# A change to a kernel

A Trainium2 kernel in raw Bass. Each change is traced through the code before it is run; then its result is given, and at the end why.

## The inputs

From the reference program:

~~~python
D_MODEL = 1024
BATCH = 1
SEQ = 2048
DEPTH = 2
DEC_BATCH = 1
DEC_SEQ = 512
PAST_LEN = 128
N_MIXERS = 2
EPS = 1e-6
N_MEM = 256
MEM_HEADS = 4
MEM_HDIM = 64
MEM_WIDTH = MEM_HEADS * MEM_HDIM
MLA_HEADS = 12
QK_NOPE = 64
QK_ROPE = 32
QK_HEAD = QK_NOPE + QK_ROPE
V_HEAD = 64
Q_LORA = 384
KV_LORA = 256
MLA_WIDTH = MLA_HEADS * V_HEAD
ROPE_BASE = 10000.0
Q_BLOCK = 128
CHUNK = 128
SG_GROUPS = 8
SG_WIDTH = 768
SG_GDIM = SG_WIDTH // SG_GROUPS
BRANCH = MLA_WIDTH + MEM_WIDTH
IN_A = Q_LORA + KV_LORA + QK_ROPE + MEM_WIDTH + BRANCH
IN_B = 2 * SG_WIDTH + MEM_WIDTH + BRANCH
N_A = (DEPTH + 1) // 2
N_B = DEPTH // 2
kernel_name = 'hybrid_mla_sgu_memory_encoder'
_drawn_inputs = setup_inputs
def setup_inputs(seed: int = 0) -> dict:
    key = jax.random.key(seed)
    ks = jax.random.split(key, 22)
    f = jnp.float32
    def nrm(k, shape, scale):
        return jax.random.normal(k, shape, f) * scale
    def gain(k, shape):
        return 1.0 + 0.02 * jax.random.normal(k, shape, f)
    return {
        'x_prompt': nrm(ks[0], (BATCH, SEQ, D_MODEL), 1.0),
        'x_sample': nrm(ks[1], (DEC_BATCH, DEC_SEQ, D_MODEL), 1.0),
        'mem_prompt': nrm(ks[2], (BATCH, N_MEM, D_MODEL), 1.0),
        'mem_sample': nrm(ks[3], (DEC_BATCH, N_MEM, D_MODEL), 1.0),
        'ln_g': gain(ks[4], (DEPTH, D_MODEL)),
        'w_in_a': nrm(ks[5], (N_A, D_MODEL, IN_A), D_MODEL ** -0.5),
        'a_qlat_g': gain(ks[6], (N_A, Q_LORA)),
        'a_kvlat_g': gain(ks[7], (N_A, KV_LORA)),
        'a_w_uq': nrm(ks[8], (N_A, Q_LORA, MLA_HEADS * QK_HEAD), Q_LORA ** -0.5),
        'a_w_ukv': nrm(ks[9], (N_A, KV_LORA, MLA_HEADS * (QK_NOPE + V_HEAD)), KV_LORA ** -0.5),
        'a_q_norm_g': gain(ks[10], (N_A, QK_HEAD)),
        'a_k_norm_g': gain(ks[11], (N_A, QK_HEAD)),
        'w_in_b': nrm(ks[12], (N_B, D_MODEL, IN_B), D_MODEL ** -0.5),
        'b_v_norm_g': gain(ks[13], (N_B, SG_WIDTH)),
        'b_w_s': nrm(ks[14], (N_B, SG_GROUPS, CHUNK, CHUNK), CHUNK ** -0.5),
        'b_bias': 1.0 + 0.1 * jax.random.normal(ks[15], (N_B, SG_GROUPS, CHUNK), f),
        'mem_norm_g': gain(ks[16], (DEPTH, D_MODEL)),
        'w_mem_kv': nrm(ks[17], (DEPTH, D_MODEL, 2 * MEM_WIDTH), D_MODEL ** -0.5),
        'mem_q_norm_g': gain(ks[18], (DEPTH, MEM_HDIM)),
        'mem_k_norm_g': gain(ks[19], (DEPTH, MEM_HDIM)),
        'w_out': nrm(ks[20], (DEPTH, BRANCH, D_MODEL), BRANCH ** -0.5),
    }
def setup_inputs(seed=0):
    import zlib
    import numpy as np
    out = dict(_drawn_inputs(seed))
    spreads = {}
    factors = {'ln_g': 4.082,
     'a_qlat_g': 8.0,
     'a_kvlat_g': 8.0,
     'a_q_norm_g': 8.0,
     'a_k_norm_g': 8.0,
     'b_v_norm_g': 8.0,
     'mem_norm_g': 8.0,
     'mem_q_norm_g': 8.0,
     'mem_k_norm_g': 8.0}
    for name, (base, spread) in spreads.items():
        noise = np.random.default_rng([zlib.crc32(name.encode()), seed]).standard_normal(out[name].shape)
        drawn = base * np.exp(spread * noise) if base else spread * noise
        out[name] = __import__('jax').numpy.asarray(drawn.astype(out[name].dtype))
    for name, factor in factors.items():
        out[name] = (out[name] * factor).astype(out[name].dtype)
    return out
~~~

## The kernel

This version passes the check below. Parts that the changes do not touch are left out, as marked.

~~~python
from contextlib import ExitStack
import numpy as np
import concourse.bass as bass
from concourse import mybir
ALU = mybir.AluOpType
ACT = mybir.ActivationFunctionType
AX = mybir.AxisListType
F32 = mybir.dt.float32
F32R = mybir.dt.float32r
P = 128
D = 1024
KD = D // P
PROMPT, SAMPLE, MEM = 2048, 512, 256
TOK = PROMPT + SAMPLE
TILES = TOK // P
PT_TILES = PROMPT // P
MEM_TILES = 2 * MEM // P
EPS = 1e-6
QL, KVL, RP, NOPE, VH, NH = 384, 256, 32, 64, 64, 12
QK = NOPE + RP
LATK = (QL + KVL) // P
MH, MHD = 4, 64
MW = MH * MHD
MIX = 768
SGG, SGD = 8, 96
BLK = 512
def f32(ap):
    return ap.bitcast(F32)
# ... lines 29 to 46 left out
    def sb(self, name, shape, dt=F32):
        return self.ctx.enter_context(self.nc.sbuf_tensor(f"{self.name}_{name}", shape, dt))
# ... lines 49 to 53 left out
def after(eng, sem, value):
    if not isinstance(value, int) or value > 0:
        eng.wait_ge(sem, value)
# ... lines 57 to 60 left out
        self.loaded = [s.sem(f"w_loaded{n}") for n in range(self.SLOTS)]
# ... lines 62 to 74 left out
        at = n % self.slots * self.width
# ... lines 76 to 88 left out
        for name, rows, n in plan.parts:
# ... lines 90 to 105 left out
    def round_hi(self, act, a=0, b=None):
        for n, (name, k, _, _) in list(enumerate(self.plan.steps))[a:b]:
            act.wait_ge(self.plan.raw.loaded[n % self.plan.slots], self.plan.value[n])
            act.copy(self.hi[name][:, k, :], self.plan.slot(n)).then_inc(self.rounded, 1)
    def take_lo(self, dve, a=0, b=None):
        for n, (name, k, _, _) in list(enumerate(self.plan.steps))[a:b]:
            dve.wait_ge(self.rounded, n + 1)
            dve.tensor_tensor(self.lo[name][:, k, :], self.plan.slot(n), f32(self.hi[name][:, k, :]),
                              ALU.subtract).then_inc(self.split, 1)
# ... lines 115 to 117 left out
def product(pe, out, a_hi, a_lo, w_hi, w_lo, first, last):
    pe.matmul(out, a_hi, w_hi, start=first, stop=False)
    pe.matmul(out, a_hi, w_lo, start=False, stop=False)
    return pe.matmul(out, a_lo, w_hi, start=False, stop=last)
# ... lines 122 to 124 left out
        self.n, self.slot, self.half, self.known = j * 2 + a, a % 2, j + a // 2, isinstance(j, int)
    def within(self, tiles):
        return not self.known or 0 <= self.n < tiles
def run_tiles(eng, drain, step, peel=2):
# ... lines 129 to 135 left out
class NormTranspose:
    SLOTS = 3
    def __init__(self, s, K, order, gains, hT, banks, used, lean=False):
        self.K, self.order, self.gains, self.hT = K, order, gains, hT
        self.N = len(order)
        self.banks, self.used, self.lean = banks, used, lean
        self.at = {i: n for n, (i, _, _) in enumerate(order)}
# ... lines 143 to 150 left out
        self.g_in, self.sq, self.eps_in, self.rstd_in, self.xs_in, self.turned, self.hi_in, self.lo_in = (
            s.sem(n) for n in ("n_gains", "n_sq", "n_eps", "n_rstd_in", "n_xs_in", "n_turned", "n_hi_in",
                               "n_lo_in"))
# ... lines 154 to 161 stand in the diff
        for tile, rows in zip(self.g, self.gains):
            sp.dma_start(tile[:], rows.broadcast_to([P, D])).then_inc(self.g_in, 16)
# ... lines 164 to 173 left out
    def square(self, act, n):
        act.wait_ge(self.x_in[n % 2], (n // 2) * 16 + 16)
        after(act, self.sq, n)
        if self.lean:
            after(act, self.turned, (n - 1) * 2)
        out = self.xs[:, n % 2, :] if self.lean else self.junk[:]
        act.activation(out, self.x[:, n % 2, :], ACT.Square, scale=float(D) ** -0.5,
                       accum_out=self.ms[:, n % 2:n % 2 + 1]).then_inc(self.sq, 1)
# ... lines 182 to 204 left out
    def round_hi(self, act, n, half):
        act.wait_ge(self.turned, n * 2 + (half + 1))
        u = n % self.slots
        if half == 0:
            after(act, self.stored[u], (n // self.slots) * 16)
            after(act, self.used, self.products_before(n - self.slots + 1))
        act.copy(self.h[:, u, 0, half * BLK:(half + 1) * BLK], self.pt[half % self.banks][:]).then_inc(self.hi_in, 1)
    def take_lo(self, dve, n, half):
        hs = slice(half * BLK, (half + 1) * BLK)
        u = n % self.slots
        dve.wait_ge(self.hi_in, n * 2 + (half + 1))
        dve.tensor_tensor(self.h[:, u, 1, hs], self.pt[half % self.banks][:], f32(self.h[:, u, 0, hs]),
                          ALU.subtract).then_inc(self.lo_in, 1)
# ... lines 218 to 221 left out
def latents(nc, K, A, plan, following, order, gains, hT, latT, kpe_all):
    QW, KW = QL, KVL + RP
    with Space(nc, "lat") as s:
# ... lines 225 to 237 left out
        norm = NormTranspose(s, K, order, gains, hT, 2, mm)
# ... lines 239 to 243 left out
        with nc.Block() as block:
            @block.sync
            def _(sp):
# ... lines 247 to 266 left out
                for u in range(2):
# ... lines 268 to 279 stand in the diff
                        product(pe, a[:, 0, 0:QW], hh, hl, w.hi["wq"][:, k], w.lo["wq"][:, k],
                                k == 0, k == KD - 1)
# ... lines 282 to 284 left out
                def turn(i):
                    pe.wait_ge(normed, i + 1)
                    after(pe, lo_in, i)
                    for k in range(LATK):
                        m = pe.transpose(pt[:, k * P:(k + 1) * P], ln[:, i % 2, k * P:(k + 1) * P], K.ident[:])
                    m.then_inc(turned, 1)
# ... lines 291 to 301 stand in the diff
            @block.scalar
# ... lines 303 to 317 left out
                def round_hi(i):
                    act.wait_ge(turned, i + 1)
                    after(act, stored[i % 2], (i // 2) * 16)
                    act.copy(st[:, i % 2, 0, :], pt[:, 0:QL + KVL]).then_inc(hi_in, 1)
# ... lines 322 to 367 left out
                def take_lo(i):
                    dve.wait_ge(hi_in, i + 1)
                    dve.tensor_tensor(st[:, i % 2, 1, :], pt[:, 0:QL + KVL], f32(st[:, i % 2, 0, :]),
                                      ALU.subtract).then_inc(lo_in, 1)
# ... lines 372 to 385 left out
def heads(nc, K, A, plan, following, latT, kpe_all, qT, kT, vS):
    G, HPG = 3, 4
    H = RP // 2
    QW, NW = NH * QK, NH * NOPE
    KB = QW // P // G
    with Space(nc, "hd") as s:
# ... lines 392 to 409 left out
        ks = s.sb("ks", [P, NH, NOPE])
# ... lines 411 to 413 left out
        stq = s.sb("stq", [QK, G, HPG, 2, P], F32R)
        stk = s.sb("stk", [P, G, 2, KB, P], F32R)
# ... lines 416 to 418 left out
        tabs, made, gains, q_mm, kv_mm, q_sq, k_sq, q_red, k_red, q_mean, k_mean, q_rstd, k_rstd = (
            s.sem(n) for n in ("tabs", "made", "gains", "q_mm", "kv_mm", "q_sq", "k_sq", "q_red", "k_red",
                               "q_mean", "k_mean", "q_rstd", "k_rstd"))
        q_sc, k_sc, k_rope, q_m, q_rope, v_hi, v_lo, q_out, k_out = (
            s.sem(n) for n in ("q_sc", "k_sc", "k_rope", "q_m", "q_rope", "v_hi", "v_lo", "q_out", "k_out"))
        q_turned, k_turned, q_hi, k_hi, q_lo, k_lo = (
            s.sem(n) for n in ("q_turned", "k_turned", "q_hi", "k_hi", "q_lo", "k_lo"))
        lat_in = [s.sem(f"lat{u}") for u in range(2)]
        v_out = [s.sem(f"v_out{u}") for u in range(2)]
        q_st = [s.sem(f"q_st{c}") for c in range(G)]
        k_st = [s.sem(f"k_st{c}") for c in range(G)]
        TABLES, K_TABLES = 4, 9
        DRAIN = 2
        with nc.Block() as block:
            @block.sync
            def _(sp):
                def load_lat(t):
                    sp.dma_start(f32(lat[:, t.slot]), latT[bass.ds(t.n, 1)].rearrange(
# ... lines 437 to 451 stand in the diff
                                 ).then_inc(v_out[t.slot], 16)
# ... lines 453 to 475 left out
                for u in range(2):
# ... lines 477 to 483 stand in the diff
                    if c == 0:
# ... lines 485 to 541 left out
                def step(j, u):
                    queries(Tile(j, u), Tile(j, u, -2))
                    keys_values(Tile(j, u), Tile(j, u, -1))
                run_tiles(pe, DRAIN, step)
            @block.scalar
            def _(act):
                w.round_hi(act)
                def copy_q(t, c):
# ... lines 550 to 552 left out
                    after(act, q_st[c], t.n * 16)
                    act.activation(stq[:, c, :, 0], pt[1 - c % 2][0:QK], ACT.Copy,
# ... lines 555 to 561 stand in the diff
                    act.copy(vst[:, t.slot, :, 1, :], kv[:, :, NOPE:]).then_inc(v_hi, 1)
                def key_square(t):
                    act.wait_ge(kv_mm, t.n + 1)
# ... lines 565 to 646 left out
                def step(j, u):
                    t = Tile(j, u)
                    query_root(t)
                    query_rope(t)
                    key_root(t)
                    key_rope(t)
                run_tiles(pool, 0, step)
            @block.vector
            def _(dve):
# ... lines 656 to 658 left out
                def low_q(t, c):
                    dve.wait_ge(q_hi, t.n * G + (c + 1))
                    dve.scalar_tensor_tensor(stq[:, c, :, 1, :], pt[1 - c % 2][0:QK], gcol[:, 0:1],
                                             f32(stq[:, c, :, 0, :]), ALU.mult, ALU.subtract
                                             ).then_inc(q_lo, 1)
# ... lines 664 to 706 left out
                def step(j, u):
# ... lines 708 to 718 left out
                    if t1.within(TILES):
# ... lines 720 to 729 stand in the diff
    COUNT = NH * PARTS
    UNITS, ADDS, PIECES = 34, 29, 68
    LEAD = 22
    def __init__(self, n):
        self.n, self.head, self.part = n, n // self.PARTS, n % self.PARTS
# ... lines 735 to 737 left out
        self.slot, self.quad, self.kv = n % 2, n % 4, self.head % 2
        self.half, self.turn = n // 2, n // 4
# ... lines 740 to 751 left out
    head, rest = g // Chunk.UNITS, g % Chunk.UNITS
# ... lines 753 to 757 left out
def max_pieces(c, t):
    at = 2 * (c.g0 + t) + Chunk.LEAD
    head, rest = at // Chunk.PIECES, at % Chunk.PIECES
    ahead = Chunk(head * Chunk.PARTS + min(rest // 16, Chunk.PARTS - 1))
    return ahead, [at - ahead.mx0, at - ahead.mx0 + 1] if ahead.exists() else []
def attention(nc, K, qT, kT, vS, omix, sums_out):
# ... lines 764 to 769 stand in the diff
        v = s.sb("v", [P, 2, TILES, VR + 1], F32R)
# ... lines 771 to 781 left out
        half = s.sb("half", [VH, BLK])
# ... lines 783 to 793 left out
        q_load = [s.sem(f"q_load{u}") for u in range(4)]
        kh_load = [s.sem(f"kh_load{u}") for u in range(2)]
        kl_load = [s.sem(f"kl_load{u}") for u in range(2)]
        v_load = [s.sem(f"v_load{u}") for u in range(2)]
        row_in = [s.sem(f"row{u}") for u in range(2)]
# ... lines 799 to 804 stand in the diff
            return c.n > 0
        def free_of_sum(c, t):
# ... lines 807 to 809 left out
            return u.sum0 + max(at, 1)
        with nc.Block() as block:
# ... lines 812 to 824 stand in the diff
                                 ).then_inc(v_load[head % 2], 16)
# ... lines 826 to 876 left out
                for u in range(2):
                    n = 48 * (Chunk.COUNT) // 2 - (16 if u == 0 else 0)
                    sp.wait_ge(o_out[u], n + (16 if u != last.slot else 0))
            @block.tensor
            def _(pe):
                def scores(c, t):
# ... lines 883 to 889 stand in the diff
                        ks = slice((c.tile0 + 2 * t + b) * P, (c.tile0 + 2 * t + b + 1) * P)
                        pe.matmul(sc[g][:, b, :], kt[:, c.kv, 0, ks], qt[:, c.quad, 0, :], start=True,
# ... lines 892 to 896 left out
                    m.then_inc(scored, 1)
# ... lines 898 to 905 stand in the diff
                                  kt[0:QK, c.kv, 0, kb * BLK:(kb + 1) * BLK], start=True,
# ... lines 907 to 1043 left out
            def _(dve):
# ... lines 1045 to 1072 left out
                def step(c):
                    for t in range(c.pairs):
                        low_of(c, t)
                        if has_before(c) and t == 1:
                            halves(before(c, 1))
                        maxima(*max_pieces(c, t))
                run_chunks(dve, step)
# ... lines 1080 to 1087 stand in the diff
    return i, (u - back) % 2, not isinstance(i, int) or 0 <= i < TILES
# ... lines 1089 to 1091 left out
        self.rows = [x[n * per * P:(n + 1) * per * P, c0:c0 + width].rearrange("(k p) n -> p k n", p=P)
                     for n in range(KD // per)]
# ... lines 1094 to 1097 left out
def gate_memory(nc, K, plan, following, g_k, g_q, hT, first_row, omix, sgT, name, sums=None, inv_s=None):
    SC = float(MHD) ** -0.5
    TB = 2
    W = TB * P
    NB, FT = TILES // TB, D // P
    PAIRS = FT // 2
    with Space(nc, name) as s:
# ... lines 1105 to 1113 left out
        M = MemoryRows(s)
        h = s.sb("h", [P, 2, TB, 2, D], F32R)
        gk = s.sb("gk", [P, 1])
        kn = s.sb("kn", [P, MW])
        g = s.sb("g", [P, 1])
        sq = s.sb("sq", [P, MW])
# ... lines 1120 to 1127 stand in the diff
        inv = s.sb("inv", [P, MH])
        up = s.sb("up", [MHD, 2 * W])
        rows = s.sb("rows", [P, 2, NH * TOK // P]) if sums is not None else None
        gate = [s.ps(f"gate{u}", [P, 2, W]) for u in range(2)]
        q_ps = s.ps("q", [P, MW])
        s_ps = s.ps("s", [P, MH, MEM])
        p_ps = s.ps("p", [P, MH * 2, P])
        ot = s.ps("ot", [P, 2 * W])
        (g_in, q_mm, squared, red, mean_in, rstd_in, normed, turned, qh, ql, scored, top_in, ntop_in, exps,
         inv_in, pn_in, p_turned, ph, plo, valued, up_in, o_in, gate_mm, sg_in, rows_in, total_in, all_inv,
         inv_out) = (s.sem(n) for n in (
# ... lines 1139 to 1152 stand in the diff
        with nc.Block() as block:
# ... lines 1154 to 1202 left out
            def _(pe):
# ... lines 1204 to 1217 left out
                def turn_memory(i):
                    pe.wait_ge(k_normed, i + 1)
                    after(pe, k_lo, 4 * i)
                    for n in range(2):
                        m = pe.transpose(t_ps[:, n, :], kn[:, n * P:(n + 1) * P], K.ident[:])
                    m.then_inc(k_turned, 1)
                def q_of(i):
# ... lines 1225 to 1228 left out
                    for k in range(KD):
                        if i == 0 and k % 4 == 0:
                            w.ready(pe, "q", k // 4)
                        ks = slice(k * P, (k + 1) * P)
# ... lines 1233 to 1272 stand in the diff
                    after(pe, plo, i)
                    for n in range(MH * 2):
                        m = pe.transpose(p_ps[:, n, :], e[:, i % 2, n // 2, (n % 2) * P:(n % 2 + 1) * P],
                                         K.ident[:])
                    m.then_inc(p_turned, 1)
                def values(b, half):
# ... lines 1279 to 1282 left out
                    for n in range(2 * half, 2 * half + 2):
                        out = ot[:, (n % 2) * W:(n % 2 + 1) * W]
                        for c in range(2):
                            vt = M.v[:, group, c, n].rearrange("p a d -> p (a d)")
# ... lines 1287 to 1292 stand in the diff
                    gates(b, 0)
                    turn_q(i)
# ... lines 1295 to 1322 stand in the diff
                for i in range(TILES):
                    pool.wait_ge(mean_in, i + 1)
                    pool.tensor_tensor(rstd[:], mean[:], K.mhalf[:, 0:MH], ALU.pow).then_inc(rstd_in, 1)
            @block.scalar
            def _(act):
                def memory_parts(i):
# ... lines 1329 to 1331 left out
                    act.activation(sq[:], a[:, 0:MW], ACT.Square, scale=float(MHD) ** -0.5
                                   ).then_inc(k_sq, 1)
                    act.copy(M.v[:, i // 2, i % 2, :, 0, :],
# ... lines 1335 to 1356 stand in the diff
                    act.activation(sq[:], q_ps[:], ACT.Square, scale=float(MHD) ** -0.5
                                   ).then_inc(squared, 1)
# ... lines 1359 to 1365 stand in the diff
                    after(act, inv_in, i)
                    for n in range(MH):
                        act.activation(e[:, i % 2, n, :], s_ps[:, n, :], ACT.Exp, bias=ntop[:, n:n + 1],
                                       scale=SC, accum_out=total[:, n:n + 1]).then_inc(exps, 1)
# ... lines 1370 to 1373 left out
                def silu(b, pair):
                    m = b * PAIRS + pair
                    act.wait_ge(gate_mm, m + 1)
                    after(act, sg_out[m % 2], 16 * (m // 2))
                    act.activation(sg[:, m % 2, :], gate[m % 2][:].rearrange("p f t -> p (f t)"), ACT.Silu
                                   ).then_inc(sg_in, 1)
                def upper(b, half):
# ... lines 1381 to 1397 stand in the diff
                    upper(b, 1)
                    silu(b, 3)
                blocks(act, step)
            @block.vector
            def _(dve):
# ... lines 1403 to 1412 left out
                def memory_scale(i):
# ... lines 1414 to 1416 left out
                    dve.tensor_tensor(kn[:].rearrange("p (h n) -> p h n", h=MH),
                                      a[:, 0:MW].rearrange("p (h n) -> p h n", h=MH),
                                      rstd[:].rearrange("p (h o) -> p h o", o=1).broadcast_to(
# ... lines 1420 to 1436 stand in the diff
                w.take_lo(dve, 8, 9)
                for i in range(1, MEM_TILES):
                    memory_parts(i)
# ... lines 1440 to 1451 stand in the diff
                                      ALU.add).then_inc(red, 1)
                    dve.wait_ge(red, i + 1)
                    dve.tensor_scalar(mean[:], mean[:], EPS, 1.0, ALU.add, ALU.mult).then_inc(mean_in, 1)
                def norm_scale(i):
                    dve.wait_ge(rstd_in, i + 1)
                    after(dve, turned, i)
                    dve.tensor_tensor(qn[:].rearrange("p (h n) -> p h n", h=MH),
                                      q_ps[:].rearrange("p (h n) -> p h n", h=MH),
# ... lines 1460 to 1468 stand in the diff
                    dve.wait_ge(top_in, i + 1)
                    after(dve, exps, i * MH)
                    dve.tensor_scalar(ntop[:], top[:], -SC, None, ALU.mult).then_inc(ntop_in, 1)
                def divide(i):
                    dve.wait_ge(exps, i * MH + MH)
                    dve.reciprocal(inv[:], total[:]).then_inc(inv_in, 1)
                    dve.wait_ge(inv_in, i + 1)
                    for n in range(MH):
                        dve.tensor_scalar(e[:, i % 2, n, :], e[:, i % 2, n, :], inv[:, n:n + 1], None,
                                          ALU.mult).then_inc(pn_in, 1)
# ... lines 1479 to 1483 left out
                def halves(b, half):
# ... lines 1485 to 1503 stand in the diff
                blocks(dve, step)
def gated_output(nc, K, plan, following, omix, sgT, rows_of, rows_to, name, inv_s=None):
    DIV = MIX // P
    with Space(nc, name) as s:
# ... lines 1508 to 1522 left out
        with nc.Block() as block:
            @block.sync
            def _(sp):
                def load_o(i):
# ... lines 1527 to 1529 left out
                    if inv_s is not None:
                        for n in range(2):
                            rows = inv_s[:, ts].rearrange("(k e) (o t) -> e o k t", e=2, o=1)[n]
# ... lines 1533 to 1540 stand in the diff
                for i in range(TILES):
# ... lines 1542 to 1567 left out
            def _(act):
                def round_og(i):
                    act.wait_ge(mixed, i + 1)
# ... lines 1571 to 1579 stand in the diff
            def _(dve):
# ... lines 1581 to 1594 left out
                def add(i):
# ... lines 1596 to 1599 left out
                    dve.tensor_tensor(y[:, u, :], acc[u][:].rearrange("p c n -> p (c n)"), x[:, u, :],
# ... lines 1601 to 1609 stand in the diff
                    if i + 1 < TILES:
# ... lines 1611 to 1613 left out
def spatial(nc, K, A, plan, following, order, gains, hT, omix):
    G2, GR = SGG // 2, SGG // 2
    with Space(nc, "sg") as s:
# ... lines 1617 to 1625 left out
        v_hi = s.sb("v_hi", [P, SGG, 2, SGD], F32R)
        v_lo = s.sb("v_lo", [P, SGG, 2, SGD], F32R)
# ... lines 1628 to 1634 left out
        norm = NormTranspose(s, K, order, gains, hT, 1, mm, lean=True)
# ... lines 1636 to 1643 left out
        with nc.Block() as block:
# ... lines 1645 to 1688 left out
                def turn(i):
                    if here(i):
                        pe.wait_ge(o_in, (i // 2 + 1) * SGG)
                        after(pe, copied, i)
                        for k in range(MIX // P):
                            m = pe.transpose(pt[:, k * P:(k + 1) * P], uo[:, i % 4, k * P:(k + 1) * P], K.ident[:])
                        m.then_inc(turned, 1)
# ... lines 1696 to 1781 left out
            def _(dve):
# ... lines 1783 to 1802 left out
                def step(i):
# ... lines 1804 to 1812 left out
                    if here(i):
# ... lines 1814 to 1822 left out
                        dve.tensor_tensor(v_lo[:, :, n, :], parts, f32(v_hi[:, :, n, :]),
                                          ALU.subtract).then_inc(vl, 1)
                tiles(dve, step)
def build(nc, A):
    def scratch(name, shape):
# ... lines 1828 to 1835 stand in the diff
    inv_s = scratch("inv_s", [NH, TOK])
# ... lines 1837 to 1920 left out
    gq, gk = np.asarray(a_q_norm_g)[0], np.asarray(a_k_norm_g)[0]
# ... lines 1922 to 1953 left out
~~~

## The check

Each version is built for the chip and then run in the instruction-level simulator with its race detector on. The run must end, and the outputs must be finite and agree with the reference within bounds. A version can fail by a data race, a semaphore race, a deadlock, NaN or inf, wrong values, a read of memory that it has not written, or a refusal by the build. The simulator fills memory that was never written with NaN and refuses most reads of bytes that still belong to an earlier tile. The race detector takes semaphore waits and drains, with what follows from them, as order. Queue order serves between TensorE's matmuls and transposes, except in the row-tile case below; on another engine it does not order a compute instruction's write after an earlier compute instruction's read, whatever the distance. It also counts as data races, when nothing orders them, two engines on one PSUM bank and 32-partition quadrant, reads included; two matmuls from different row tiles of one tiling mode into one bank and quadrant; and two Pool instructions in which different Q7 cores both read or both write the same 16 partitions, the cores being counted from each operand's start partition. A wait on an engine's compute instruction covers its earlier compute instructions. Most reads of SBUF or PSUM bytes last written under another tensor's name are refused, padding included.

## Change 1, to the kernel above

~~~diff
--- before.py
+++ after.py
@@ -154,8 +154,7 @@
         self.x_in = [s.sem(f"n_x{u}") for u in range(2)]
         self.stored = [s.sem(f"n_stored{u}") for u in range(self.slots)]
     def between(self, a, b):
-        first = self.at[a] + 1 if a >= 0 else 0
-        return range(first, self.at[b] + 1 if b in self.at else self.N) if a < TILES - 1 else ()
+        return range(self.at[b], self.at[b + 1] if b + 1 < TILES else self.N) if 0 <= b < TILES else ()
     def products_before(self, n):
         return sum(1 for i, _, _ in self.order[:max(n, 0)] if i < TILES)
     def load_gains(self, sp):
@@ -268,12 +267,14 @@
                     sp.wait_ge(stored[u], 16 * TILES // 2)
             @block.tensor
             def _(pe):
-                def products(i):
+                def products(i, beside):
                     norm.ready(pe, i)
                     after(pe, normed, i - 1)
                     after(pe, kpe_in, i - 1)
                     a = acc[i % 2]
                     for k in range(KD):
+                        if beside and k in (2, 5):
+                            norm.turn(pe, beside[0], k // 5)
                         if i == 0:
                             w.ready(pe, "wkv", k)
                         hh, hl = (norm.part(i, n, k) for n in range(2))
@@ -291,11 +292,12 @@
                 for half in range(2):
                     norm.turn(pe, 0, half)
                 def step(i):
-                    for n in norm.between(i, i + 1):
+                    ahead = list(norm.between(i, i + 1))
+                    if ahead:
                         for half in range(2):
-                            norm.turn(pe, n, half)
+                            norm.turn(pe, ahead[0], half)
                     if here(i):
-                        products(i)
+                        products(i, ahead[1:])
                     if here(i - 1):
                         turn(i - 1)
                 steps(pe, step)
@@ -437,15 +439,12 @@
                         "o p a n -> (o p) a n")).then_inc(lat_in[t.slot], 16)
                 def store_q(t, c):
                     sp.wait_ge(q_lo, t.n * G + (c + 1))
-                    sp.dma_start(qT[c * HPG:(c + 1) * HPG, :, :, bass.ds(t.half * (2 * P) + t.slot * P, P)].rearrange(
-                        "h a d t -> d (h a) t"), f32(stq[:, c]).rearrange("d h a t -> d (h a) t")
-                        ).then_inc(q_st[c], 16)
+                    sp.dma_start(qT[bass.ds(t.n, 1), c].rearrange("o d h a t -> (o d) (h a t)"),
+                                 f32(stq[:, c]).rearrange("d h a t -> d (h a t)")).then_inc(q_st[c], 16)
                 def store_k(t, c):
                     sp.wait_ge(k_lo, t.n * G + (c + 1))
-                    for a in range(2):
-                        sp.dma_start(kT[a, c * KB * P:(c + 1) * KB * P, bass.ds(t.half * (2 * P) + t.slot * P, P)
-                                        ].rearrange("(b p) t -> p b t", p=P),
-                                     f32(stk[:, c, a])).then_inc(k_st[c], 16)
+                    sp.dma_start(kT[bass.ds(t.n, 1), c].rearrange("o p a b t -> (o p) (a b t)"),
+                                 f32(stk[:, c]).rearrange("p a b t -> p (a b t)")).then_inc(k_st[c], 16)
                 def store_v(t):
                     sp.wait_ge(v_lo, t.n + 1)
                     sp.dma_start(vS[bass.ds(t.n * P, P), :], f32(vst[:, t.slot]).rearrange("p h a n -> p (h a n)")
@@ -477,7 +476,7 @@
                     sp.wait_ge(v_out[u], 16 * TILES // 2)
                 for c in range(G):
                     sp.wait_ge(q_st[c], 16 * TILES)
-                    sp.wait_ge(k_st[c], 32 * TILES)
+                    sp.wait_ge(k_st[c], 16 * TILES)
             @block.tensor
             def _(pe):
                 def turn_k(t, c):
@@ -555,7 +554,7 @@
                                    scale=gcol[:, 0:1]).then_inc(q_hi, 1)
                 def copy_k(t, c):
                     act.wait_ge(k_turned, t.n * G + (c + 1))
-                    after(act, k_st[c], t.n * 32)
+                    after(act, k_st[c], t.n * 16)
                     act.copy(stk[:, c, 0, :], pt[c % 2][:, 0:KB]).then_inc(k_hi, 1)
                 def value_hi(t):
                     after(act, v_out[t.slot], t.half * 16)
@@ -720,10 +719,9 @@
                         low_q(t1, 0)
                         key_scale(t1)
                         low_q(t1, 1)
+                        low_q(t1, 2)
                     if t.within(TILES):
                         query_scale(t)
-                    if t1.within(TILES):
-                        low_q(t1, 2)
                 run_tiles(dve, DRAIN, step)
 class Chunk:
     PARTS = TOK // BLK
@@ -764,6 +762,7 @@
     SCALE = float(QK) ** -0.5
     VL, VR = VH, 2 * VH + 33
     ROW_LO, ROW_HI = VH, 96
+    HPG, KB, QT = 4, 3, BLK // P
     with Space(nc, "at") as s:
         kt = s.sb("kt", [QK + 1, 2, 2, TOK], F32R)
         qt = s.sb("qt", [QK + 1, 4, 2, BLK], F32R)
@@ -799,6 +798,13 @@
         o_out = [s.sem(f"o_out{u}") for u in range(2)]
         def loaded(c):
             return (c.head // 2 + 1) * 16
+        def key_pieces(head):
+            first, last = head * QK, (head + 1) * QK
+            for block in range(first // P, (last - 1) // P + 1):
+                a, b = max(first, block * P), min(last, (block + 1) * P)
+                yield a - first, block, a - block * P, b - a
+        def keys_loaded(c):
+            return 16 * sum(len(list(key_pieces(n))) for n in range(c.head % 2, c.head + 1, 2))
         def stored(c):
             return c.half * 48 - (16 if c.slot == 0 else 0)
         def has_before(c):
@@ -812,13 +818,17 @@
             @block.sync
             def _(sp):
                 def load_q(c):
-                    sp.dma_start(f32(qt[0:QK, c.quad]),
-                                 qT[c.head, :, :, c.part * BLK:(c.part + 1) * BLK].rearrange("a d t -> d a t")
-                                 ).then_inc(q_load[c.quad], 16)
+                    group, at = c.head // HPG, c.head % HPG
+                    for a in range(2):
+                        sp.dma_start(f32(qt[0:QK, c.quad, a]).rearrange("d (t n) -> d t n", n=P),
+                                     qT[c.part * QT:(c.part + 1) * QT, group, :, at, a].rearrange("t d n -> d t n")
+                                     ).then_inc(q_load[c.quad], 16)
                 def load_k(head):
                     for a, sem in ((0, kh_load), (1, kl_load)):
-                        sp.dma_start(f32(kt[0:QK, head % 2, a]), kT[a, head * QK:(head + 1) * QK, :]
-                                     ).then_inc(sem[head % 2], 16)
+                        for row0, block, p0, n in key_pieces(head):
+                            sp.dma_start(f32(kt[row0:row0 + n, head % 2, a]).rearrange("d (t n) -> d t n", n=P),
+                                         kT[:, block // KB, p0:p0 + n, a, block % KB].rearrange("t p n -> p t n")
+                                         ).then_inc(sem[head % 2], 16)
                 def load_v(head):
                     sp.dma_start(f32(v[:, head % 2, :, 0:2 * VH]),
                                  vS[:, head * (2 * VH):(head + 1) * (2 * VH)].rearrange("(t p) n -> p t n", p=P)
@@ -883,7 +893,7 @@
                     if t == 0:
                         pe.wait_ge(row_in[c.slot], c.half * 64 + 64)
                         if c.part == 0:
-                            pe.wait_ge(kl_load[c.kv], loaded(c))
+                            pe.wait_ge(kl_load[c.kv], keys_loaded(c))
                     g = (c.g0 + t) % 2
                     after(pe, p_lo, c.g0 + (t - 1))
                     for b in range(2):
@@ -898,8 +908,8 @@
                 def maximum(c, pieces):
                     for n in pieces:
                         if n == 0:
-                            pe.wait_ge(q_load[c.quad], c.turn * 16 + 16)
-                            pe.wait_ge(kh_load[c.kv], loaded(c))
+                            pe.wait_ge(q_load[c.quad], c.turn * 32 + 32)
+                            pe.wait_ge(kh_load[c.kv], keys_loaded(c))
                         after(pe, mx_in, c.mx0 + (n - 1))
                         qn, kb = (n, c.part) if c.sample else (n // 4, n % 4)
                         pe.matmul(mxp[n % 2][:], qt[0:QK, c.quad, 0, qn * P:(qn + 1) * P],
@@ -1080,8 +1090,8 @@
                 halves(Chunk(Chunk.COUNT - 1))
 class MemoryRows:
     def __init__(self, s):
-        self.k_hi = s.sb("mk_hi", [P, 2, 2, 2, MEM], F32R)
-        self.k_lo = s.sb("mk_lo", [P, 2, 2, 2, MEM], F32R)
+        self.k_hi = s.sb("mk_hi", [P, 2, MH, MEM], F32R)
+        self.k_lo = s.sb("mk_lo", [P, 2, MH, MEM], F32R)
         self.v = s.sb("mv", [P, 2, 2, MH, 2, MHD], F32R)
 def tile_back(j, u, back):
     i = j * 2 + (u - back)
@@ -1120,8 +1130,7 @@
         mean = s.sb("mean", [P, MH])
         rstd = s.sb("rstd", [P, MH])
         qn = s.sb("qn", [P, MW])
-        q_hi = s.sb("qT_hi", [P, 2, P], F32R)
-        q_lo = s.sb("qT_lo", [P, 2, P], F32R)
+        q_both = s.sb("qT_both", [P, MH, P], F32R)
         top = s.sb("top", [P, MH])
         ntop = s.sb("ntop", [P, MH])
         total = s.sb("total", [P, MH])
@@ -1139,14 +1148,16 @@
              "g_in", "q_mm", "squared", "red", "mean_in", "rstd_in", "normed", "turned", "qh", "ql", "scored",
              "top_in", "ntop_in", "exps", "inv_in", "pn_in", "p_turned", "ph", "plo", "valued", "up_in",
              "o_in", "gate_mm", "sg_in", "rows_in", "total_in", "all_inv", "inv_out"))
-        kv_mm, k_sq, k_red, k_mean, k_rstd, v_hi, v_lo, k_normed, k_turned, k_hi, k_lo, zeroed = (
+        kv_mm, k_sq, k_red, k_mean, k_rstd, v_hi, v_lo, k_normed, k_turned, k_hi, k_lo = (
             s.sem(n) for n in ("kv_mm", "k_sq", "k_red", "k_mean", "k_rstd", "v_hi", "v_lo", "k_normed",
-                               "k_turned", "k_hi", "k_lo", "zeroed"))
+                               "k_turned", "k_hi", "k_lo"))
         m_in = [s.sem(f"m{i}") for i in range(MEM_TILES)]
         h_in = [s.sem(f"h{u}") for u in range(2)]
         o_out = [s.sem(f"o_out{u}") for u in range(2)]
         sg_out = [s.sem(f"sg_out{u}") for u in range(2)]
         t_ps = ot[:, 0:2 * P].rearrange("p (n t) -> p n t", n=2)
+        def half_of(c):
+            return slice(c * MHD, (c + 1) * MHD)
         def blocks(eng, step):
             for b in range(NB):
                 step(b)
@@ -1233,40 +1244,38 @@
                         m = product(pe, q_ps[:], h[:, b % 2, n, 0, ks], h[:, b % 2, n, 1, ks],
                                     Spaced.of(w.hi["q"], k, MW), Spaced.of(w.lo["q"], k, MW), k == 0, k == KD - 1)
                     m.then_inc(q_mm, 1)
-                def gates(b, f):
+                def gates(b, f, ks=range(KD)):
                     m = b * PAIRS + f // 2
-                    if f % 2 == 0:
+                    if f % 2 == 0 and ks[0] == 0:
                         after(pe, sg_in, m - 1)
                         if m < 2:
                             pe.wait_ge(v_lo, m + 3)
                             pe.wait_ge(k_normed, m + 3)
                     fs = slice(f * P, (f + 1) * P)
-                    for k in range(KD):
+                    for k in ks:
                         if b == 0 and f == 0:
                             w.ready(pe, "g", k)
-                        ks = slice(k * P, (k + 1) * P)
+                        cs = slice(k * P, (k + 1) * P)
                         last = product(pe, gate[m % 2][:, f % 2, :], w.hi["g"][:, k, fs], w.lo["g"][:, k, fs],
-                                       h[:, b % 2, :, 0, ks], h[:, b % 2, :, 1, ks], k == 0, k == KD - 1)
-                    if f % 2 == 1:
+                                       h[:, b % 2, :, 0, cs], h[:, b % 2, :, 1, cs], k == 0, k == KD - 1)
+                    if f % 2 == 1 and ks[-1] == KD - 1:
                         last.then_inc(gate_mm, 1)
                 def turn_q(i):
                     pe.wait_ge(normed, i + 1)
                     if i == 0:
                         pe.wait_ge(k_lo, 4 * MEM_TILES)
-                    after(pe, ql, i)
+                    after(pe, ql, 2 * i)
                     after(pe, o_in, 2 * (i // TB))
                     for n in range(2):
                         m = pe.transpose(t_ps[:, n, :], qn[:, n * P:(n + 1) * P], K.ident[:])
                     m.then_inc(turned, 1)
                 def scores(i):
                     group = i // PT_TILES
-                    pe.wait_ge(ql, i + 1)
+                    pe.wait_ge(ql, 2 * i + 2)
                     after(pe, exps, i * MH)
-                    for n in range(2):
-                        out = s_ps[:, 2 * n:2 * n + 2, :].rearrange("p h m -> p (h m)")
-                        kh = M.k_hi[:, group, n].rearrange("p e m -> p (e m)")
-                        kl = M.k_lo[:, group, n].rearrange("p e m -> p (e m)")
-                        m = product(pe, out, q_hi[:, n, :], q_lo[:, n, :], kh, kl, True, True)
+                    for n in range(MH):
+                        pe.matmul(s_ps[:, n, :], q_both[:, n, :], M.k_hi[:, group, n, :], start=True, stop=False)
+                        m = pe.matmul(s_ps[:, n, :], q_both[:, n, :], M.k_lo[:, group, n, :], start=False, stop=True)
                     m.then_inc(scored, 1)
                 def turn_p(i):
                     pe.wait_ge(pn_in, i * MH + MH)
@@ -1287,6 +1296,21 @@
                             pe.matmul(out, vt, p_hi[:, 2 * n + c, :], start=c == 0, stop=False)
                             m = pe.matmul(out, vt, p_lo[:, 2 * n + c, :], start=False, stop=c == 1)
                     m.then_inc(valued, 1)
+                def rest(b):
+                    i = TB * b
+                    turn_q(i + 1)
+                    gates(b, 2)
+                    gates(b, 3)
+                    scores(i + 1)
+                    turn_p(i)
+                    gates(b, 4)
+                    gates(b, 5)
+                    turn_p(i + 1)
+                    gates(b, 6)
+                    values(b, 0)
+                    gates(b, 7, range(4))
+                    values(b, 1)
+                    gates(b, 7, range(4, KD))
                 def step(b):
                     i = TB * b
                     q_of(i)
@@ -1295,28 +1319,26 @@
                     q_of(i + 1)
                     scores(i)
                     gates(b, 1)
-                    turn_q(i + 1)
-                    gates(b, 2)
-                    scores(i + 1)
-                    turn_p(i)
-                    gates(b, 3)
-                    gates(b, 4)
-                    turn_p(i + 1)
-                    gates(b, 5)
-                    values(b, 0)
-                    gates(b, 6)
-                    values(b, 1)
-                    gates(b, 7)
+                    rest(b)
                 memory_kv(0)
-                for i in range(MEM_TILES - 1):
-                    memory_kv(i + 1)
-                    turn_memory(i)
-                turn_memory(MEM_TILES - 1)
-                blocks(pe, step)
+                memory_kv(1)
+                turn_memory(0)
+                memory_kv(2)
+                turn_memory(1)
+                memory_kv(3)
+                q_of(0)
+                turn_memory(2)
+                gates(0, 0)
+                turn_memory(3)
+                q_of(1)
+                turn_q(0)
+                gates(0, 1)
+                scores(0)
+                rest(0)
+                for b in range(1, NB):
+                    step(b)
             @block.gpsimd
             def _(pool):
-                pool.memset(f32(M.k_hi[:]), 0.0).then_inc(zeroed, 1)
-                pool.memset(f32(M.k_lo[:]), 0.0).then_inc(zeroed, 1)
                 for i in range(MEM_TILES):
                     pool.wait_ge(k_mean, i + 1)
                     pool.tensor_tensor(rstd[:], mean[:], K.mhalf[:, 0:MH], ALU.pow).then_inc(k_rstd, 1)
@@ -1335,22 +1357,19 @@
                              a[:, MW:].rearrange("p (h n) -> p h n", h=MH)).then_inc(v_hi, 1)
                 def memory_rows(i):
                     act.wait_ge(k_turned, i + 1)
-                    for n in range(2):
-                        for c in range(2):
-                            act.activation(
-                                M.k_hi[c * MHD:(c + 1) * MHD, i // 2, n, c, (i % 2) * P:(i % 2 + 1) * P],
-                                t_ps[c * MHD:(c + 1) * MHD, n, :], ACT.Copy,
-                                scale=gk[c * MHD:(c + 1) * MHD, 0:1]).then_inc(k_hi, 1)
+                    cs = slice((i % 2) * P, (i % 2 + 1) * P)
+                    for c in range(2):
+                        for to in (c, 1 - c):
+                            act.activation(M.k_hi[half_of(to), i // 2, c::2, cs], t_ps[half_of(c), :, :],
+                                           ACT.Copy, scale=gk[half_of(c), 0:1]).then_inc(k_hi, 1)
                 w.round_hi(act, 0, 7)
                 act.wait_ge(g_in, 32)
-                act.wait_ge(zeroed, 2)
                 memory_parts(0)
                 w.round_hi(act, 7, 9)
                 for i in range(1, MEM_TILES):
                     memory_parts(i)
                     memory_rows(i - 1)
                     w.round_hi(act, 7 + 2 * i, 9 + 2 * i if i < MEM_TILES - 1 else None)
-                memory_rows(MEM_TILES - 1)
                 def square(i):
                     act.wait_ge(q_mm, i + 1)
                     after(act, red, i)
@@ -1359,7 +1378,9 @@
                 def q_round(i):
                     act.wait_ge(turned, i + 1)
                     after(act, scored, i)
-                    act.activation(q_hi[:], t_ps[:], ACT.Copy, scale=g[:, 0:1]).then_inc(qh, 1)
+                    for c in range(2):
+                        act.activation(q_both[half_of(c), c::2, :], t_ps[half_of(c), :, :], ACT.Copy,
+                                       scale=g[half_of(c), 0:1]).then_inc(qh, 1)
                 def exp(i):
                     act.wait_ge(ntop_in, i + 1)
                     after(act, p_turned, i - 1)
@@ -1381,17 +1402,21 @@
                     act.wait_ge(valued, 2 * b + half + 1)
                     after(act, o_in, 2 * b + half)
                     act.copy(up[:], ot[MHD:2 * MHD, :]).then_inc(up_in, 1)
+                act.wait_ge(k_red, MEM_TILES)
+                square(0)
+                memory_rows(MEM_TILES - 1)
                 def step(b):
                     i = TB * b
-                    square(i)
+                    if b > 0:
+                        square(i)
                     q_round(i)
                     square(i + 1)
                     exp(i)
+                    q_round(i + 1)
                     silu(b, 0)
-                    q_round(i + 1)
+                    silu(b, 1)
+                    exp(i + 1)
                     p_round(i)
-                    exp(i + 1)
-                    silu(b, 1)
                     p_round(i + 1)
                     silu(b, 2)
                     upper(b, 0)
@@ -1420,17 +1445,15 @@
                                           [P, MH, MHD]), ALU.mult).then_inc(k_normed, 1)
                 def memory_rows(i):
                     dve.wait_ge(k_hi, 4 * i + 4)
-                    for n in range(2):
-                        for c in range(2):
-                            ps = slice(c * MHD, (c + 1) * MHD)
-                            cs = slice((i % 2) * P, (i % 2 + 1) * P)
-                            dve.scalar_tensor_tensor(
-                                M.k_lo[ps, i // 2, n, c, cs], t_ps[ps, n, :], gk[ps, 0:1],
-                                f32(M.k_hi[ps, i // 2, n, c, cs]), ALU.mult,
-                                ALU.subtract).then_inc(k_lo, 1)
+                    cs = slice((i % 2) * P, (i % 2 + 1) * P)
+                    for c in range(2):
+                        for to in range(2):
+                            dve.scalar_tensor_tensor(M.k_lo[half_of(to), i // 2, c::2, cs], t_ps[half_of(c), :, :],
+                                                     gk[half_of(c), 0:1],
+                                                     f32(M.k_hi[half_of(c), i // 2, c::2, cs]), ALU.mult,
+                                                     ALU.subtract).then_inc(k_lo, 1)
                 w.take_lo(dve, 0, 7)
                 dve.wait_ge(g_in, 32)
-                dve.wait_ge(zeroed, 2)
                 memory_parts(0)
                 w.take_lo(dve, 7, 8)
                 memory_scale(0)
@@ -1440,12 +1463,6 @@
                     memory_rows(i - 1)
                     memory_scale(i)
                     w.take_lo(dve, 7 + 2 * i, 9 + 2 * i if i < MEM_TILES - 1 else None)
-                memory_rows(MEM_TILES - 1)
-                if sums is not None:
-                    dve.wait_ge(rows_in, 16)
-                    dve.tensor_tensor(rows[:, 0], rows[:, 0], rows[:, 1], ALU.add).then_inc(total_in, 1)
-                    dve.wait_ge(total_in, 1)
-                    dve.reciprocal(rows[:, 0], rows[:, 0]).then_inc(all_inv, 1)
                 def norm(i):
                     dve.wait_ge(squared, i + 1)
                     dve.tensor_reduce(mean[:], sq[:].rearrange("p (h n) -> p h n", h=MH), AX.X,
@@ -1460,9 +1477,11 @@
                                       rstd[:].rearrange("p (h o) -> p h o", o=1).broadcast_to(
                                           [P, MH, MHD]), ALU.mult).then_inc(normed, 1)
                 def q_low(i):
-                    dve.wait_ge(qh, i + 1)
-                    dve.scalar_tensor_tensor(q_lo[:], t_ps[:], g[:, 0:1], f32(q_hi[:]), ALU.mult,
-                                             ALU.subtract).then_inc(ql, 1)
+                    for c in range(2):
+                        dve.wait_ge(qh, 2 * i + c + 1)
+                        dve.scalar_tensor_tensor(q_both[half_of(1 - c), c::2, :], t_ps[half_of(c), :, :],
+                                                 g[half_of(c), 0:1], f32(q_both[half_of(c), c::2, :]), ALU.mult,
+                                                 ALU.subtract).then_inc(ql, 1)
                 def maximum(i):
                     dve.wait_ge(scored, i + 1)
                     dve.tensor_reduce(top[:], s_ps[:], AX.X, ALU.max).then_inc(top_in, 1)
@@ -1485,19 +1504,28 @@
                     dve.wait_ge(up_in, 2 * b + half + 1)
                     after(dve, o_out[half], b * 16)
                     dve.tensor_tensor(ost[:, half, :], ot[0:MHD, :], up[:], ALU.add).then_inc(o_in, 1)
+                norm(0)
+                norm_scale(0)
+                memory_rows(MEM_TILES - 1)
+                if sums is not None:
+                    dve.wait_ge(rows_in, 16)
+                    dve.tensor_tensor(rows[:, 0], rows[:, 0], rows[:, 1], ALU.add).then_inc(total_in, 1)
+                    dve.wait_ge(total_in, 1)
+                    dve.reciprocal(rows[:, 0], rows[:, 0]).then_inc(all_inv, 1)
                 def step(b):
                     i = TB * b
-                    norm(i)
-                    norm_scale(i)
+                    if b > 0:
+                        norm(i)
+                        norm_scale(i)
                     q_low(i)
                     norm(i + 1)
+                    norm_scale(i + 1)
                     maximum(i)
-                    norm_scale(i + 1)
+                    q_low(i + 1)
                     divide(i)
-                    q_low(i + 1)
                     maximum(i + 1)
+                    divide(i + 1)
                     p_low(i)
-                    divide(i + 1)
                     p_low(i + 1)
                     halves(b, 0)
                     halves(b, 1)
@@ -1533,8 +1561,8 @@
                             sp.dma_start(r[n * VH:(n + 1) * VH, u], rows.broadcast_to([VH, DIV, P])
                                          ).then_inc(o_in[u], 16)
                 load_o(0)
+                load_o(1)
                 w.load_rest(sp)
-                load_o(1)
                 for u in range(2):
                     sp.dma_start(x[:, u, :], rows_of(u)).then_inc(x_in[u], 16)
                 w.load_following(sp)
@@ -1571,9 +1599,9 @@
                     after(act, mm, i - 1)
                     act.copy(og[:, i % 2, 0, :], full[:]).then_inc(hi_in, 1)
                 round_og(0)
-                w.round_hi(act, 0, 4)
+                w.round_hi(act, 0, 6)
                 round_og(1)
-                w.round_hi(act, 4)
+                w.round_hi(act, 6)
                 for i in range(2, TILES):
                     round_og(i)
             @block.vector
@@ -1601,9 +1629,9 @@
                                       ALU.add).then_inc(y_in, 1)
                 gated(0)
                 low(0)
-                w.take_lo(dve, 0, 4)
+                w.take_lo(dve, 0, 6)
                 gated(1)
-                w.take_lo(dve, 4)
+                w.take_lo(dve, 6)
                 low(1)
                 add(0)
                 for i in range(1, TILES):
@@ -1828,8 +1856,8 @@
         return nc.dram_tensor(name, shape, F32, kind="Internal").ap()
     hT = scratch("hT", [TILES + 2 * MEM_TILES, P, 2, D])
     latT = scratch("latT", [TILES, P, 2, QL + KVL])
-    qT = scratch("qT", [NH, 2, QK, TOK])
-    kT = scratch("kT", [2, NH * QK, TOK])
+    qT = scratch("qT", [TILES, 3, QK, 4, 2, P])
+    kT = scratch("kT", [TILES, 3, P, 2, 3, P])
     vS = scratch("vS", [TOK, NH * 2 * VH])
     omix = scratch("omix", [D, TOK])
     sums = scratch("sums", [2, NH, TOK])
~~~

### Trace

**Step 1. The hunks in order.**
- `between` is redefined (used by `latents` and other cut lines).
- `products(i, beside)` places `norm.turn` at k = 2 and 5.
- `store_q` and `store_k` use new layouts; `k_st` counts 16 per store.
- DVE `low_q(t1, 2)` moves ahead of `query_scale(t)`.
- `key_pieces` and `keys_loaded` are new; `load_q` becomes two DMAs, `load_k` several; waits change on `q_load`, `kh_load`, `kl_load`.
- `MemoryRows` becomes `[P, 2, MH, MEM]`; `q_both` replaces `q_hi` and `q_lo`; `zeroed` and its memsets go.
- `gates` takes a k range; PE, ACT and DVE orders change in `gate_memory`.
- `gated_output` shifts one load and a weight split from 4 to 6.
- `qT` and `kT` get new shapes.

**Step 2. `between`.** The old range is at[a]+1 to at[b] inclusive: extra rows, then tile b. The new one is at[b] to at[b+1]-1: tile b, then the extra rows after it. PE turns position 0 in its prologue, then at[1], and so on. Nothing is skipped if at[1] == 1 and each gap holds at most one row, since only `beside[0]` is turned. `order` is built in left-out lines, and the ACT and DVE callers are left out too; the printed lines show no mismatch.

**Step 3. Can a turn inside `products(i)` wait on itself?** Take n = at[i+1]+1. With two banks, half 0 needs bank 0 released by row n-1, which is tile i+1. Its `round_hi` waits `products_before(n-1-3+1)`, that is order[:at[i+1]-2], which excludes tile i whether or not a row lies between. So tile i+1 clears before `products(i)` ends. The memory row's own `round_hi` may wait for `products(i)`, but no turn inside `products(i)` needs that. k // 5 gives 0 and 1. The transposes fall between accumulating matmuls on `acc`, but clear bits only in their own `pt` bank.

**Step 4. Query scratch.** The store writes qT[t, c, d, h, a, n] from stq [96, 4, 2, 128]; both sides flatten (h a t) to 1024. The load for head 5, part 2 takes tiles 8..11, group 1, at 1, as [t, d, n] turned to [d, t, n], matching `d (t n)`. Two DMAs add 32 per turn, and `c.turn * 32 + 32` is the full total, which the Trainium skill's DMA page requires before data counts as landed.

**Step 5. Key scratch.** Old row c·384 + b·128 + p maps to block = row // 128, c = block // 3, b = block % 3. Head 0 is block 0, rows 0..95. Head 1 is block 0 from 96 (32 rows) plus block 1 from 0 (64). Head 2 is block 1 from 64 (64) plus block 2 (32). Head 3 is block 2 from 32 (96). Pieces run 1, 2, 2, 1. `keys_loaded` gives 16, 32, 48, 48 for heads 0..3, equal to what `load_k` has added on each parity. Last head 11: odd heads add 2+1+2+1+2+1 = 9 pieces, 144. Both printed waits use the new function. The store adds 16 per tile and c; the reuse wait is `t.n * 16` and the end wait 16·TILES, in agreement.

**Step 6. `low_q(t1, 2)` earlier.** It waits `q_hi`, from ACT `copy_q`, from PE's transpose. A cycle needs ACT's `copy_q`, with what stands ahead of it in ACT's queue, or that transpose, to depend on `query_scale(t)`. It reads t1's row, and bank `pt[1]` is released by `low_q(t1, 0)`, already ahead. The bodies of PE's `queries` and `keys_values` and ACT's step body are left out; no printed edge closes a cycle.

**Step 7. Memory keys.** For c, heads c and c+2 are `c::2`, and `t_ps[half_of(c), :, :]` holds heads 2n+c. Each c writes both halves, so every byte of `k_hi` and `k_lo` is written and the memsets are not missed. Increments stay four per tile, so `4 * i + 4`, `4 * i` and `4 * MEM_TILES` hold. DVE's SBUF tensor and scalar start in the same half, and its other input is PSUM; only the output shifts partitions.

**Step 8. `q_both`.** For head n, half n % 2 holds hi and the other lo, against the same k in both halves, so two matmuls sum all four terms. Each head's pair finishes before the next `start=True` in that bank. Could DVE at c=0 clash with ACT at c=1? DVE reads `t_ps` partitions 0..63 while ACT reads 64..127: other quadrants of the bank. In `q_both` half 1, DVE writes `0::2` and ACT `1::2`, disjoint. Reuse: ACT waits `scored` i, whose PE work waited `ql` 2i, and DVE follows `qh`. `turn_q` waits `ql` 2i too.

**Step 9. The prologue.** PE `gates(0, 0)` needs `v_lo` 3, `k_normed` 3 and all "g" weights. DVE reaches its last `take_lo` after `memory_scale(3)`, which needs `turn_memory(2)`, ahead of `gates(0, 0)` on PE. `turn_memory(3)` then has `k_normed` 4 and `k_lo` 12. ACT waits `k_red` 4 before `square(0)` overwrites `sq`. DVE `norm(0)` rewrites `mean` after `memory_scale(3)`, itself behind the pool's power through `rstd`. `turn_q(0)` waits `k_lo` 16, so `t_ps` is free; DVE reaches 16 after `norm_scale(0)`, with no need of `turn_q`.

**Step 10. Block loop, first trip.** ACT runs q_round(0), square(1), exp(0), q_round(1), silu 0, silu 1, exp(1), p_round(0). DVE runs q_low(0), norm(1), norm_scale(1), maximum(0), q_low(1), divide(0), maximum(1), divide(1), p_low(0). q_round(1) needs `turned` 2, from `turn_q(1)` at the head of `rest`, which has `normed` 2 and `ql` 2. silu 1 needs `gate_mm` 2, from `gates(0, 3)`, ahead of `scores(1)`. `turn_p(1)` needs `pn_in` 8 and `plo` 1; exp(1), then divide(1), then p_low(0) supply them. `gates(0, 6)` needs `sg_in` 2, silu 1. At b = 1, `gates(1, 0)` needs `sg_in` 3, silu(0, 2), which precedes `upper(0, 0)`. The last block repeats this.

**Step 11. Lost orders.** `p_low(0)` used to stand before `divide(1)`. Does the reciprocal now overwrite `inv` while `divide(0)`'s products read it? DVE order alone does not serve. But `maximum(1)` sits between and waits `top_in` 2 on its own reduce, issued after those products; that wait covers them. `total` is guarded by `after(act, inv_in, i)`; `e` slots by `p_turned` i-1; `ntop` by `exps`; `qn` by `turned`.

**Step 12. Split gate.** `gates(b, 7, range(4))` neither starts a wait nor increments; the second part begins at k=4 without `start` and increments `gate_mm`. `values(b, 1)` between them uses bank `ot`.

**Step 13. `gated_output`.** ACT splits 6 weights, then `round_og(1)`; DVE mirrors it with `gated(1)` after 6. SP's `load_o(1)` fills the second slot first, and no printed wait makes it depend on weights.

**Step 14. Weighing.** No fault follows from the printed lines. The riskiest new access is the second write to `inv`, closed by `dve.wait_ge(top_in, i + 1)`; the unseen part is `order` and the other callers of `between`, where a miss would hang. The forecast is a pass.

Verdict before the run: it passes the check (chance of passing: 82 in 100).

### Result

The version passed the check. It also gave the right result on a Trainium2 chip.

## Why change 1 passed

A near version deadlocked:

~~~text
DeadlockException: Deadlock detected!
simulate(): machine quiescent with 5 timeline(s) still parked — deadlock:
  The program has branches, so an instruction said to be still to come may never run.
  Core 0: PE is stuck at I-1664 (EventSemaphore, just before kernel.py:119): lat_n_lo_in (Sem130) is 54 and must be >= 56. Everything found on this core that adds to it has run; DVE I-2724 (TensorTensor, kernel.py:215) is the last in program order.
  Core 0: DVE is stuck at I-2741 (EventSemaphore, just before kernel.py:366): lat_rstd (Sem115) is 19 and must be >= 20. PL I-2386 (TensorTensor, kernel.py:349) would add 1, but comes 2 instructions after I-2383, where PL is stuck.
[cut]
~~~

From that version to this one:

~~~diff
--- before.py
+++ after.py
@@ -155,5 +155,5 @@
         self.stored = [s.sem(f"n_stored{u}") for u in range(self.slots)]
     def between(self, a, b):
-        return range(self.at[b], self.at[b + 1] if b + 1 in self.at else self.N) if 0 <= b < TILES else ()
+        return range(self.at[b], self.at[b + 1] if b + 1 < TILES else self.N) if 0 <= b < TILES else ()
     def products_before(self, n):
         return sum(1 for i, _, _ in self.order[:max(n, 0)] if i < TILES)
~~~

The easiest place to break is the last tile in `between`. `order` holds rows that are not tiles (`products_before` counts only `i < TILES`), and `hT` has 20 + 8 = 28 rows, and `self.at` must have a key 20: without one both versions' tests choose alike for every b, yet only one version deadlocked.

The near version tested `b + 1 in self.at`. At b = 19 the range then ended at the position of row 20, an extra row already passed, so `range(at[19], at[20])` was empty. PE's `step(18)` then turned nothing ahead, and `step(19)` still called `products(19)`.

The message fits. PE needs `lat_n_lo_in` 56, two halves of 28 rows, and finds 54, or 27 rows. Everything found that adds to it has run, so the last row's `take_lo` is not in DVE's program either; its caller is cut, so a use of `between` there is likely. DVE is parked at `lat_rstd` 19 of 20, likely the same tile's chain downstream.

The passing line asks `b + 1 < TILES`. At b = 19 it takes `self.N`, giving `range(at[19], N)`, so the last tile is turned. For b = 0 to 18 both tests choose `at[b + 1]`. The rule comes from the code and the message. Besides the simulator pass, the result reports a right run on the chip.

The trace in hindsight. Step 2 met the deciding line but never ran its last trip. Its "The new one is at[b] to at[b+1]-1" is false at b = 19: there the passing line runs from at[19] to N-1, and that branch is what keeps the kernel alive. The forecast therefore stood without the reason the near version exposes; step 14 only said that a miss in `order` or the callers "would hang" and ranked the write to `inv` as riskiest.

Recounted and holding: 16, 32, 48, 48 and 144 for the keys, 32 per query turn, `ql` 2 and `pn_in` 8. Steps 2 and 6 rested on left-out lines, and step 3 on the unseen `turn` and `slots`. The result settles for this build that every row PE waits for is turned and that the moved `low_q` closes no cycle.

To carry over. When a range over a mixed row order is rewritten to end at the next tile's position, run its last trip: a membership test can find a non-tile row with the next number and leave the range empty.
